# A change to a kernel

A Trainium2 kernel in raw Bass. Each change is traced through the code before it is run; then its result is given, and at the end why.

## The inputs

From the reference program:

~~~python
D_MODEL = 1024
BATCH = 1
SEQ = 256
DEPTH = 1
DEC_BATCH = 1
DEC_SEQ = 32
PAST_LEN = 256
CHUNK = 64
EPS = 1e-6
D_POOL = D_MODEL // 2
POOL_WINDOWS = (2, 4, 8, 16)
POOL_GROUPS = len(POOL_WINDOWS)
POOL_GW = D_POOL // POOL_GROUPS
POOL_OUT_GW = D_MODEL // POOL_GROUPS
POOL_PAD = max(POOL_WINDOWS) - 1
D_CONV = D_MODEL // 2
CONV_WIDTH = 31
CONV_PAD = CONV_WIDTH - 1
N_EXPERTS = 32
TOP_K = 4
D_FF = D_MODEL
SWIGLU_LIMIT = 7.0
SWIGLU_ALPHA = 1.702
D_IN = D_POOL + 2 * D_CONV
kernel_name = "hybrid_pool_conformer_moe_stream_step"
_drawn_inputs = setup_inputs
def setup_inputs(seed: int = 0) -> dict:
    key = jax.random.key(seed)
    ks = jax.random.split(key, 32)
    f32 = jnp.float32
    def nrm(k, shape, scale):
        return jax.random.normal(k, shape, f32) * scale
    D = D_MODEL
    return {
        "x_prompt": nrm(ks[0], (BATCH, SEQ, D), 1.0),
        "x_sample": nrm(ks[1], (DEC_BATCH, DEC_SEQ, D), 1.0),
        "state_pool": nrm(ks[2], (DEPTH, DEC_BATCH, POOL_PAD, D_POOL), 1.0),
        "state_conv": nrm(ks[3], (DEPTH, DEC_BATCH, CONV_PAD, D_CONV), 1.0),
        "c_prompt": nrm(ks[4], (BATCH, D), 1.0),
        "c_sample": nrm(ks[5], (DEC_BATCH, D), 1.0),
        "norm1_g": 1.0 + nrm(ks[6], (DEPTH, D), 0.02),
        "norm2_g": 1.0 + nrm(ks[7], (DEPTH, D), 0.02),
        "final_g": 1.0 + nrm(ks[8], (D,), 0.02),
        "w_ada": nrm(ks[9], (DEPTH, D, 6 * D), 0.3 * D ** -0.5),
        "b_ada": nrm(ks[10], (DEPTH, 6 * D), 0.02),
        "w_in": nrm(ks[11], (DEPTH, D, D_IN), D ** -0.5),
        "pool_w": nrm(ks[12], (DEPTH, POOL_GROUPS, POOL_GW, POOL_OUT_GW), POOL_GW ** -0.5),
        "pool_scale": 1.0 + nrm(ks[13], (DEPTH, D), 0.02),
        "conv_dw": nrm(ks[14], (DEPTH, CONV_WIDTH, D_CONV), CONV_WIDTH ** -0.5),
        "conv_b": nrm(ks[15], (DEPTH, D_CONV), 0.02),
        "conv_ln_g": 1.0 + nrm(ks[16], (DEPTH, D_CONV), 0.02),
        "conv_ln_b": nrm(ks[17], (DEPTH, D_CONV), 0.02),
        "conv_w_out": nrm(ks[18], (DEPTH, D_CONV, D), D_CONV ** -0.5),
        "gate_w": nrm(ks[19], (DEPTH, D, 2 * D), D ** -0.5),
        "gate_b": nrm(ks[20], (DEPTH, 2 * D), 0.02),
        "w_out": nrm(ks[21], (DEPTH, D, D), D ** -0.5),
        "router_w": nrm(ks[22], (DEPTH, D, N_EXPERTS), D ** -0.5),
        "router_b": nrm(ks[23], (DEPTH, N_EXPERTS), 0.01),
        "exp_w_gate": nrm(ks[24], (DEPTH, N_EXPERTS, D, D_FF), D ** -0.5),
        "exp_b_gate": nrm(ks[25], (DEPTH, N_EXPERTS, D_FF), 0.01),
        "exp_w_up": nrm(ks[26], (DEPTH, N_EXPERTS, D, D_FF), D ** -0.5),
        "exp_b_up": nrm(ks[27], (DEPTH, N_EXPERTS, D_FF), 0.01),
        "exp_w_down": nrm(ks[28], (DEPTH, N_EXPERTS, D_FF, D), D_FF ** -0.5),
        "exp_b_down": nrm(ks[29], (DEPTH, N_EXPERTS, D), 0.01),
    }
def setup_inputs(seed=0):
    import zlib
    import numpy as np
    out = dict(_drawn_inputs(seed))
    spreads = {}
    factors = {'state_pool': 3.946,
     'norm2_g': 4.665,
     'final_g': 8.887,
     'pool_scale': 7.116,
     'conv_b': 8.0,
     'conv_ln_g': 8.0,
     'conv_ln_b': 8.0,
     'gate_b': 8.0,
     'router_b': 4.356,
     'exp_b_gate': 31.609,
     'exp_b_up': 32.96,
     'exp_b_down': 64.0}
    for name, (base, spread) in spreads.items():
        noise = np.random.default_rng([zlib.crc32(name.encode()), seed]).standard_normal(out[name].shape)
        drawn = base * np.exp(spread * noise) if base else spread * noise
        out[name] = __import__('jax').numpy.asarray(drawn.astype(out[name].dtype))
    for name, factor in factors.items():
        out[name] = (out[name] * factor).astype(out[name].dtype)
    return out
~~~

## The kernel

This version passes the check below. Parts that the changes do not touch are left out, as marked.

~~~python
from contextlib import ExitStack
import concourse.bass as bass
from concourse import mybir
F32 = mybir.dt.float32
I32 = mybir.dt.int32
ALU = mybir.AluOpType
ACT = mybir.ActivationFunctionType
AX = mybir.AxisListType.X
P = 128
D = 1024
KD = D // P
NP_TOK, NS_TOK = 256, 32
TOK = NP_TOK + NS_TOK
TT = 3
ROWS = [P, P, NS_TOK]
EPS = 1e-6
WINDOWS = (2, 4, 8, 16)
POOL_PAD = max(WINDOWS) - 1
WIDTH = 31
CONV_PAD = WIDTH - 1
DC = D // 2
CT = DC // P
E = 32
TOPK = 4
LIMIT = 7.0
FAR = 3.4028234e38
ALPHA = 1.702
SLOTS = 64
MAX_ITEMS_E = -(-TOK // SLOTS)
MAX_ITEMS = E + TOPK * TOK // SLOTS
N_TAB = MAX_ITEMS + 2
HALF = 512
PSEG = [(POOL_PAD, 0, NP_TOK), (2 * POOL_PAD + NP_TOK, NP_TOK, NS_TOK)]
CSEG = [(CONV_PAD, 0, NP_TOK), (2 * CONV_PAD + NP_TOK, NP_TOK, NS_TOK)]
PEXT = TOK + 2 * POOL_PAD
CEXT = TOK + 2 * CONV_PAD
CW = CEXT - CONV_PAD
ARENA = 17660
EARLY_PAIR, LATE_PAIR = ARENA - 4096, 7168
RING = 12
SLOT = 2 * D
PIECES = 12
PAIRS = 8
PER_EXPERT = 6
FRONT = ([("scale", 0, j) for j in range(4)] + [("in", c, 0) for c in (4, 2)]
# ... lines 46 to 49 left out
N_FRONT = len(FRONT)
F_END = -(-N_FRONT // RING) * RING
USES = [len([f for f in range(N_FRONT) if f % RING == s and FRONT[f][0] != "none"]) for s in range(RING)]
CONV_SPLIT = 18
UNSHIFTED = 4
MEAN_AT, VAR_AT, STATES_AT = 6, 8, 10
ROUTED_COPIES = 8
COUNT_BANK, OWNER_BANK = 5, 2
C_N1, C_GB, C_PS, C_CB, C_LG, C_LB, N_COLS = 0, 8, 24, 32, 36, 40, 44
def build(nc, x_prompt, x_sample, state_pool, state_conv, c_prompt, c_sample, norm1_g, norm2_g, final_g,
# ... lines 60 to 62 left out
    with ExitStack() as ctx:
        def sb(name, shape, dt=F32):
            return ctx.enter_context(nc.sbuf_tensor(name, shape, dt))
        def sem(name):
            return ctx.enter_context(nc.semaphore(name))
        ring = sb("ring", [P, RING, SLOT])
        x = sb("x", [P, TT, D])
        h2 = sb("h2", [P, TT, D])
        ident = sb("ident", [P, P])
        upto = sb("upto", [P, P])
        ones = sb("ones", [P, P])
# ... lines 74 to 90 left out
        stat = sb("stat", [P, 32])
# ... lines 92 to 105 left out
        def view(start, *shape):
            n = 1
            for s in shape:
                n *= s
            a = arena[:, start:start + n]
            if len(shape) == 2:
                a = a.rearrange("p (a b) -> p a b", b=shape[1])
            return a
# ... lines 114 to 142 left out
        g2h = biases[:, 1, :].rearrange("p (a n) -> p a n", a=2)
        x2T = view(9216, KD, 2 * P)
        x2T_s = cT
        rw_g = [view(2048, KD, E), rw]
        junk = view(6400, HALF)
        junk2 = view(11776, HALF)
        ysb = view(2304, 2, HALF)
        xs = view(2304 + D, D // 4)
        xg = view(5376, HALF)
        xgT = view(5888, HALF)
        ohwT = view(6400, TT * P)
        gmin = view(0, HALF)
        gsig = view(512, HALF)
        ucl = view(1024, HALF)
        acts = view(1536, HALF)
        actT = view(4608, HALF)
        bias_down = view(11264, HALF)
        same_row = view(11264, P)
        y_s = h2[:, 2, 0:D // 4]
# ... lines 162 to 165 left out
        count = rt[0:E, 2, 0, 0:1]
        over = rt[0:E, 2, 1, 0:MAX_ITEMS_E]
        fgb = ring[:, 0, 0:D]
        fgq = ring[:, 0, D:D + D // 4]
        B_GATE, B_UP = slice(E, 2 * E), slice(2 * E, 3 * E)
        bias_rows = biases[:, 0, :]
        LOOKUP = slice(3 * E, 4 * E)
        routedT = biases[LOOKUP, 0, 0:2 * TOK].rearrange("p (a n) -> p a n", a=2)
        ybuf = h2
        ln_mean, ln_var = view(6912, CW), view(6912 + CW, CW)
        def slots(q, k):
            if q < RING:
                return ring[:, q:q + k, :].rearrange("p s n -> p (s n)")
            at = (EARLY_PAIR, LATE_PAIR)[(q - RING) // 2] + SLOT * (q % 2)
            return arena[:, at:at + SLOT * k]
        bank = [ctx.enter_context(nc.psum_tensor(f"bank{i}", [P, HALF], F32)) for i in range(8)]
# ... lines 182 to 202 left out
        fg_ld = sem("fg_ld")
# ... lines 204 to 260 left out
        sqrt_ready = sem("sqrt_ready")
        mean2 = sem("mean2")
# ... lines 263 to 309 left out
        y_ev = sem("y_ev")
        scat_mm = sem("scat_mm")
        scat_add = sem("scat_add")
        col_ready = sem("col_ready")
        ssq3 = sem("ssq3")
        last_mm = sem("last_mm")
        parts_ready = sem("parts_ready")
        parts_mm = sem("parts_mm")
        x3_ready = sem("x3_ready")
        y_ready = sem("y_ready")
        stored = sem("stored")
        mod_rows = nc.dram_tensor("mod_rows", (2, 2, 2 * D), F32, kind="Internal").ap()
        wada_v = w_ada[0].rearrange("(k p) n -> k p n", p=P)
# ... lines 323 to 332 left out
        def row_order(ap, j):
            return ap.rearrange("p (q j) -> p q j", j=4)[:, :, j]
        def half_rows(ap, hh):
            return ap.rearrange("p (h a x) -> p h a x", h=2, a=2)[:, :, hh, :]
        def blocks(ap):
            return ap.rearrange("p (b i r) -> p b r i", b=4, r=4)
        def square_moves(hh, s, u):
            src = xg[64 * hh + 32 * s:64 * hh + 32 * s + 32, :].rearrange("p (h u r j) -> p h u r j", h=2, u=2, r=4)[:, :, u, :, :]
            dst = xgT[64 * hh + 32 * u:64 * hh + 32 * u + 32, :].rearrange("p (h r s j) -> p h r s j", h=2, r=4, s=2)[:, :, :, s, :]
            return dst, src
# ... lines 343 to 358 left out
        def front_ready(eng, f):
            eng.wait_ge(slot_ld[f % RING], 16 * (f // RING + 1))
# ... lines 361 to 369 left out
        def last_bank(t, hh):
            return bank[(6, 3)[t] + hh][:, :]
        def quarter(rows_of_d, q):
            return rows_of_d[:, D // 4 * q:D // 4 * (q + 1)]
        def quadrant(buf, q):
            return buf[32 * q:32 * q + NS_TOK, 0:D // 4]
        block = ctx.enter_context(nc.Block())
        @block.sync
        def _(sp):
            for t in range(2):
                sp.dma_start(x[:, t, :], x_prompt[0, P * t:P * (t + 1), :]).then_inc(x_ld[t], 16)
            sp.dma_start(x[0:NS_TOK, 2, :], x_sample[0]).then_inc(x_ld[2], 16)
            for f in range(N_FRONT):
                if f >= RING:
                    sp.wait_ge(piece_used, f - RING + 1)
                if FRONT[f][0] != "none":
                    src, dst = front_piece(f)
                    sp.dma_start(dst, src).then_inc(slot_ld[f % RING], 16)
            def load(e, q):
                i, p = q % PER_EXPERT, q % PAIRS
                w = (wg_v, wu_v, wd_v)[i // 2]
                sp.dma_start(slots(2 * p, 2), w[e][:, i % 2, :]).then_inc(pair_ld[p], 16)
            def front_use(i):
                return max(f for f in range(N_FRONT) if f % RING in (2 * i, 2 * i + 1)) + 1
            order = sorted(range(PER_EXPERT), key=front_use)
            for i in order:
                if i == order[3]:
                    sp.wait_ge(act_c_ready, 1)
                    sp.wait_ge(cst_mm, 4)
                    sp.wait_ge(rows_out[1], 64)
                    load(1, PER_EXPERT)
                sp.wait_ge(piece_used, front_use(i))
                load(0, i)
            sp.wait_ge(logit_mm, TT)
            load(1, PER_EXPERT + 1)
            sp.wait_ge(base_ready, 1)
            def refill(g, qs):
                at = None
                for q in qs:
                    before, i = (q - PAIRS) // PER_EXPERT, (q - PAIRS) % PER_EXPERT
                    if i == 0 or at is None:
                        at = sp.value_load(base_i[0:1, bass.ds(g * 4 + (before + 1), 1)], min_val=1, max_val=MAX_ITEMS)
                    sp.wait_ge(piece_used, at * PIECES + (F_END - PIECES + 2 * i + 2))
                    load(g * 4 + q // PER_EXPERT, q)
            with sp.Fori(0, E // 4 - 1) as g:
                refill(g, range(PAIRS, PAIRS + 4 * PER_EXPERT))
            refill(E // 4 - 1, range(PAIRS, 4 * PER_EXPERT))
            at = sp.value_load(base_i[0:1, E - 1:E], min_val=E - 1, max_val=MAX_ITEMS)
            sp.wait_ge(piece_used, at * PIECES + (F_END - PIECES + PIECES))
            fg_row = final_g.rearrange("(a d) -> a d", a=1)
            sp.dma_start(fgb, fg_row.broadcast_to([P, D])).then_inc(fg_ld, 16)
            for q in range(4):
                sp.dma_start(fgq[32 * q:32 * q + 32, :], quarter(fg_row, q).broadcast_to([32, D // 4])).then_inc(fg_ld, 16)
            for t in range(2):
                sp.wait_ge(y_ready, t + 1)
                sp.dma_start(y_prompt[0, P * t:P * (t + 1), :], ybuf[:, t, :]).then_inc(stored, 16)
            sp.wait_ge(y_ready, TT)
            for q in range(4):
                sp.dma_start(quarter(y_sample[0], q), y_s[32 * q:32 * q + 32, :]).then_inc(stored, 16)
            sp.wait_ge(stored, 16 * (16 + 2 + 4))
        @block.gpsimd
        def _(pool):
            g = nc.gpsimd
            n = [0]
            def step(ins):
                n[0] += 1
                ins.then_inc(chain_p, 1)
                pool.wait_ge(chain_p, n[0])
            step(g.memset(ident[:, :], 0.0))
            g.affine_select(out=ident[:, :], in_=ident[:, :], compare_op=ALU.not_equal, fill=1.0, base=0,
                            pattern=[[-1, P]], channel_multiplier=1).then_inc(const, 1)
            g.memset(ones[:, :], 1.0).then_inc(const, 1)
            g.memset(cT[:, :, :], 0.0).then_inc(const, 1)
            step(g.memset(ada_sel[:, :, :], 0.0))
# ... lines 444 to 515 left out
        def _(act):
# ... lines 517 to 611 left out
            def spread(buf, b, at, done):
                for gg, r in ((0, P), (1, NS_TOK)):
                    act.dma_start(buf[0:r, gg, :], mod_rows[b][gg:gg + 1, D * at:D * (at + 1)].broadcast_to([r, D])) \
                        .then_inc(done, 16)
# ... lines 616 to 633 left out
            for at, src in ((B_GATE, exp_b_gate), (B_UP, exp_b_up)):
                act.dma_start(bias_rows[at, :], src[0]).then_inc(bias_ld, 16)
            a.activation(stat[:, 31:32], stat[:, 30:31], ACT.Sqrt)
            def root(t, count):
                a.activation(stat[0:ROWS[t], 4 + t:5 + t], stat[0:ROWS[t], t:t + 1], ACT.Sqrt, scale=1.0 / D,
                             bias=stat[0:ROWS[t], 11:12]).then_inc(sqrt_ready, 1)
            act.wait_ge(x2_ready, 1)
            a.activation(h2[0:NS_TOK, 2, :], x[0:NS_TOK, 2, :], ACT.Square, accum_out=stat[0:NS_TOK, 2:3]).then_inc(ssq2, 1)
            act.wait_ge(ssq2, 1)
            root(2, 1)
            for hh in range(2):
                cs = slice(HALF * hh, HALF * (hh + 1))
                act.wait_ge(x2_ready, 2 + hh)
                a.activation(h2[:, 0, cs], x[:, 0, cs], ACT.Square, accum_out=stat[:, 12 + hh:13 + hh]).then_inc(ssq2, 1)
                if hh == 0:
                    act.wait_ge(x2_turned, 2)
                    a.activation(x2T[:, 0:4, 0:P], bank[0][:, :].rearrange("p (k n) -> p k n", k=4), ACT.Copy).then_inc(x2T_act, 1)
            act.wait_ge(mean2, 2)
            root(0, 2)
            act.wait_ge(x2_ready, 4)
            a.activation(junk, x[:, 1, 0:HALF], ACT.Square, accum_out=stat[:, 14:15]).then_inc(ssq2, 1)
            act.wait_ge(x2_ready, 5)
            a.activation(junk2[:, 0:256], x[:, 1, HALF:HALF + 256], ACT.Square, accum_out=stat[:, 15:16]).then_inc(ssq2, 1)
            act.wait_ge(x2_turned, 4)
            a.activation(x2T[:, 0:4, P:2 * P], bank[0][:, :].rearrange("p (k n) -> p k n", k=4), ACT.Copy).then_inc(x2T_act, 1)
            act.wait_ge(x2_turned, 5)
            a.activation(x2T[:, 4:6, P:2 * P], bank[1][:, 0:256].rearrange("p (k n) -> p k n", k=2), ACT.Copy).then_inc(x2T_act, 1)
            act.wait_ge(x2_ready, 6)
            a.activation(junk2[:, 256:512], x[:, 1, HALF + 256:D], ACT.Square, accum_out=stat[:, 16:17]).then_inc(ssq2, 1)
            act.wait_ge(mean2, 3)
            root(1, 3)
            act.wait_ge(rstd1_ready, 1)
# ... lines 666 to 672 left out
            def move_squares():
                for s, u in ((0, 0), (1, 0), (0, 1), (1, 1)):
                    ins = a.activation(*square_moves(1, s, u), ACT.Copy)
                ins.then_inc(xgT_act, 1)
            act.wait_ge(xg_ev, 1)
            move_squares()
            act.wait_ge(h2_ready, TT)
            act.wait_ge(h2_last, 1)
            for q in range(4):
# ... lines 682 to 689 left out
                move_squares()
                act.wait_ge(lookup_mm, n + 1)
                act.wait_ge(scat_mm, n * 2 + 2)
                a.activation(ohwT[:, 0:TOK], bank[7][:, 0:TOK], ACT.Copy).then_inc(weight_ready, 1)
            act.wait_ge(ssq2, 6)
            a.activation(stat[:, 31:32], stat[:, 30:31], ACT.Sqrt)
            def last_root(t):
                act.wait_ge(mean2, 4 + t)
                a.activation(stat[:, 4 + t:5 + t], stat[:, 8 + t:9 + t], ACT.Sqrt).then_inc(sqrt_ready, 1)
            for t in range(2):
                for hh in range(2):
                    act.wait_ge(x3_ready, 2 * t + hh + 1)
                    a.activation(ring[:, 2 + t, HALF * hh:HALF * (hh + 1)], x[:, t, HALF * hh:HALF * (hh + 1)],
                                 ACT.Square, accum_out=stat[:, 18 + 3 * hh + t:19 + 3 * hh + t]).then_inc(ssq3, 1)
                    if t == 1 and hh == 0:
                        last_root(0)
            act.wait_ge(x3_ready, 5)
            a.activation(ring[:, 1, 0:D // 4], xs, ACT.Square, accum_out=stat[:, 20:21]).then_inc(parts_ready, 1)
            last_root(1)
            last_root(2)
        @block.vector
        def _(dve):
            v = nc.vector
            n = [0]
            def step(ins):
                n[0] += 1
                ins.then_inc(chain_v, 1)
                dve.wait_ge(chain_v, n[0])
            def rstd(sums, count):
                ins = v.tensor_scalar(stat[:, 8:11], sums, 1.0 / D, EPS, ALU.mult, ALU.add)
                ins.then_inc(mean2, 1)
                dve.wait_ge(sqrt_ready, count)
                step(v.reciprocal(stat[:, 4:7], stat[:, 4:7]))
            step(v.memset(stat[:, :], 0.0))
# ... lines 724 to 731 left out
            v.tensor_tensor(cT[:, :, 0:2], c_cols[:, :].rearrange("p (g k) -> p k g", g=2),
                            csig[:, :].rearrange("p (g k) -> p k g", g=2), ALU.mult).then_inc(cT_ready, 1)
            dve.wait_ge(ssq, TT)
            rstd(stat[:, 0:3], 1)
            for t in range(TT):
                r = ROWS[t]
                v.tensor_scalar(h2[0:r, t, :], x[0:r, t, :], stat[0:r, 4 + t:5 + t], None, ALU.mult).then_inc(xn_ready, 1)
            def untransposed(k):
                dve.wait_ge(xT, k + 1)
                v.tensor_copy(hS[:, k, :], bank[k % 4][:, 0:TOK]).then_inc(xT_ev, 1)
# ... lines 742 to 748 left out
            def columns(at):
                return bank[7][:, at:at + 16].rearrange("p (r j g) -> p j r g", r=4, j=2)
# ... lines 751 to 787 left out
            def glu(tiles):
                for c in tiles:
                    m_in = c + 2 if c < 2 else c + 4
                    dve.wait_ge(in_mm, m_in + 1)
                    dve.wait_ge(sig_ready, c + 1)
                    for c0, t0, m in CSEG:
                        ins = v.tensor_tensor(uc_ext[:, c, c0:c0 + m], bank[m_in % 4][:, t0:t0 + m],
                                              sig_g[:, c, t0:t0 + m], ALU.mult)
                    ins.then_inc(u_ready, 1)
# ... lines 797 to 853 left out
            def wide_cols(g):
                return bank[7][:, 0:32].rearrange("p (r q g) -> p q r g", r=4, q=4)[:, 0:2, :, g].unsqueeze(3).broadcast_to([P, 2, 4, E])
# ... lines 856 to 896 left out
            def add_output(r, t, cuts, after=0):
                if after:
                    dve.wait_ge(x2_ready, after)
                parts = [view(12288 + cs.start, cs.stop - cs.start)[0:r, :] for cs, _ in cuts]
                for part, (cs, src) in zip(parts, cuts):
                    v.tensor_tensor(part, src, g1b[0:r, t // 2, cs], ALU.mult).then_inc(wo_ev, 1)
                wo_reads[0] += len(cuts)
                dve.wait_ge(wo_ev, wo_reads[0])
                for part, (cs, _) in zip(parts, cuts):
                    ins = v.tensor_tensor(x[0:r, t, cs], x[0:r, t, cs], part, ALU.add)
                ins.then_inc(x2_ready, 1)
            def norm2(t):
                r, gg = ROWS[t], t // 2
                step(v.scalar_tensor_tensor(out=h2[0:r, t, :], in0=x[0:r, t, :], scalar=stat[0:r, 4 + t:5 + t],
                                            in1=a2b[0:r, gg, :], op0=ALU.mult, op1=ALU.mult))
                v.tensor_tensor(h2[0:r, t, :], h2[0:r, t, :], sh2b[0:r, gg, :], ALU.add).then_inc(h2_ready, 1)
            def choose(t, nth):
                r = ROWS[t]
                step(v.scalar_tensor_tensor(out=logit[0:r, t, :], in0=bank[6][0:r, E * t:E * (t + 1)],
                                            scalar=stat[0:r, 4 + t:5 + t], in1=cst[0:r, t // 2, :],
                                            op0=ALU.mult, op1=ALU.add))
                dve.sem_inc(logit_read, 1)
                step(v.max(top[0:r, t, :], logit[0:r, t, :]))
                v.tensor_scalar(rt[0:r, 4, t, :], logit[0:r, t, :], top[0:r, t, 0:1], None, ALU.subtract).then_inc(shifted, 1)
                step(v.memset(top[0:r, t, TOPK:8], FAR))
                step(v.match_replace(rt[0:r, 0, t, :], top[0:r, t, :], logit[0:r, t, :], -FAR))
                v.tensor_tensor(rt[0:r, 6, t, :], rt[0:r, 0, t, :], logit[0:r, t, :], ALU.not_equal).then_inc(sel_ready, 1)
                dve.wait_ge(sel_ready, nth)
            def first_slots(t, src):
                r = ROWS[t]
                return v.tensor_scalar(oh[0:r, t, :], slot_1[0:r, :], src[0:r, 0:1], rt[0:r, 6, t, 0:1], ALU.is_equal, ALU.mult)
            def ranked(t, src):
                r = ROWS[t]
                return v.tensor_tensor(routed[0:r, 0, t, 0:E], src[0:r, :], rt[0:r, 6, t, :], ALU.mult)
# ... lines 931 to 973 left out
            v.tensor_tensor(stat[:, 1:2], stat[:, 3:4], stat[:, 16:17], ALU.add).then_inc(mean2, 1)
            dve.wait_ge(sqrt_ready, 4)
            v.reciprocal(stat[:, 5:6], stat[:, 5:6]).then_inc(rstd1_ready, 1)
            dve.wait_ge(rstd1_ready, 1)
# ... lines 978 to 987 left out
            step(v.tensor_reduce(count, over, AX, ALU.add))
            v.tensor_scalar(count_b, ones[0:E, :], count, None, ALU.mult).then_inc(count_ready, 1)
            dve.wait_ge(table_mm, 4)
            v.tensor_copy(base_i[0:1, 1:E + 1], bank[COUNT_BANK][0:1, E:2 * E]).then_inc(base_ready, 1)
            v.tensor_scalar(begun[:, 1:N_TAB + 1], slot_no[0:E, 0:N_TAB], bank[COUNT_BANK][0:E, 2 * E:2 * E + 1], None,
                            ALU.is_ge).then_inc(begun_ready, 1)
            def turn_tokens(n_next):
                dve.wait_ge(xg_mm, n_next + 1)
                v.transpose(xg, blocks(bank[0][:, :])).then_inc(xg_ev, 1)
                dve.wait_ge(xg_ev, n_next + 1)
                for s, u in ((0, 0), (1, 0), (0, 1), (1, 1)):
                    ins = v.tensor_copy(*square_moves(0, s, u))
                ins.then_inc(xgT_dve, 1)
# ... lines 1001 to 1008 left out
            dve.wait_ge(owner_ready, 1)
            dve.wait_ge(exp_ready, TT)
            step(v.tensor_tensor(rt[:, 5, :, :], rt[:, 5, :, :], rt[:, 6, :, :], ALU.mult))
            step(v.tensor_reduce(stat[:, 24:27], rt[:, 5, :, :], AX, ALU.add))
# ... lines 1013 to 1021 left out
            for q in range(4):
                m = TT if q == 0 else 2
                for i in range(2):
                    at = TOK * i + 32 * q
                    dst = biases[LOOKUP, 0, at:at + P * m].rearrange("p (t n) -> p t n", t=m)[:, :, 0:32]
                    v.tensor_copy(dst, turned[32 * q:32 * q + 32, TT * i:TT * i + m, :]).then_inc(routedT_ready, 1)
            dve.wait_ge(routedT_ready, ROUTED_COPIES)
            dve.wait_ge(ohwT_zero, 1)
            v.tensor_copy(ohwT[0:E, 0:TOK], routedT[:, 1, :])
            v.tensor_copy(ohwT[SLOTS:SLOTS + E, 0:TOK], routedT[:, 1, :]).then_inc(ohwT_ev, 1)
            dve.wait_ge(spread_ld[2], 64)
            dve.wait_ge(bd_ld, 32)
            dve.wait_ge(h2_last, 1)
            for gg in range(2):
                ins = v.tensor_tensor(ysb[:, gg, :], bias_down, g2h[:, gg, :], ALU.mult)
            ins.then_inc(y_ev, 1)
            dve.wait_ge(y_ev, 1)
            step(v.tensor_tensor(same_row[:, 0:32], ident[:, 0:32], ident[:, 32:64], ALU.add))
            for q in (2, 3):
                step(v.tensor_tensor(same_row[:, 0:32], same_row[:, 0:32], ident[:, 32 * q:32 * q + 32], ALU.add))
            for q in (1, 2, 3):
                ins = v.tensor_copy(same_row[:, 32 * q:32 * q + 32], same_row[:, 0:32])
            ins.then_inc(same_made, 1)
            items = dve.value_load(base_i[0:1, E:E + 1], min_val=E, max_val=MAX_ITEMS)
            def one_hot():
                for t in range(TT):
                    ins = v.tensor_scalar(oh[:, t, :], slot_no[:, :], item_col[:, 0, t:t + 1], None, ALU.is_equal)
                ins.then_inc(oh_ready, 1)
            def add_back(tiles, count):
                dve.wait_ge(scat_mm, count)
                for t in tiles:
                    if t == 2:
                        ins = v.tensor_tensor(xs, xs, bank[5][:, 0:D // 4], ALU.add)
                        continue
                    for hh in range(2):
                        cs = slice(HALF * hh, HALF * (hh + 1))
                        ins = v.tensor_tensor(x[:, t, cs], x[:, t, cs], bank[6 + hh][:, :], ALU.add)
                ins.then_inc(scat_add, 1)
            dve.wait_ge(xs_ready, 1)
            with dve.Fori(0, items) as n_e:
# ... lines 1062 to 1085 left out
                turn_tokens(n_e + 1)
                dve.wait_ge(weight_ready, n_e + 1)
                v.scalar_tensor_tensor(out=ohwT[:, 0:TOK], in0=bank[6][:, 0:TOK], scalar=slot_first[:, bass.ds(n_e, 1)],
                                       in1=ohwT[:, 0:TOK], op0=ALU.is_equal, op1=ALU.mult).then_inc(ohwT_ev, 1)
                dve.wait_ge(y_mm, n_e + 1)
                for gg in range(2):
                    ins = v.tensor_tensor(ysb[:, gg, :], bank[5][:, :], g2h[:, gg, :], ALU.mult)
                ins.then_inc(y_ev, 1)
            dve.wait_ge(ssq2, 6)
            v.memset(stat[:, 18:24], 0.0)
            for t in range(2):
                for hh in range(2):
                    cs = slice(HALF * hh, HALF * (hh + 1))
                    dve.wait_ge(last_mm, 2 * t + hh + 1)
                    v.tensor_tensor(x[:, t, cs], x[:, t, cs], last_bank(t, hh), ALU.add).then_inc(x3_ready, 1)
            dve.wait_ge(last_mm, 5)
            v.tensor_tensor(xs, xs, bank[5][:, 0:D // 4], ALU.add).then_inc(x3_ready, 1)
            def last_mean(t, total):
                v.tensor_scalar(stat[:, 8 + t:9 + t], total, 1.0 / D, EPS, ALU.mult, ALU.add).then_inc(mean2, 1)
            def finish(t, out, src, gain):
                dve.wait_ge(sqrt_ready, 5 + t)
                step(v.reciprocal(stat[:, 4 + t:5 + t], stat[:, 4 + t:5 + t]))
                v.scalar_tensor_tensor(out=out, in0=src, scalar=stat[:, 4 + t:5 + t], in1=gain,
                                       op0=ALU.mult, op1=ALU.mult).then_inc(y_ready, 1)
            for t in range(2):
                dve.wait_ge(ssq3, 2 * t + 2)
                step(v.tensor_tensor(stat[:, t:t + 1], stat[:, 18 + t:19 + t], stat[:, 21 + t:22 + t], ALU.add))
                last_mean(t, stat[:, t:t + 1])
                if t == 0:
                    dve.wait_ge(fg_ld, 16 * 5)
                else:
                    dve.wait_ge(parts_mm, 1)
                    last_mean(2, bank[2][:, 0:1])
                finish(t, ybuf[:, t, :], x[:, t, :], fgb)
            finish(2, y_s, xs, fgq)
        @block.tensor
        def _(pe):
            mm, tr = nc.tensor.matmul, nc.tensor.transpose
            def keep_warm(count, out, src):
                for _ in range(count):
                    mm(out, ident[:, :], src, start=True, stop=True)
            def fill(count):
                for _ in range(count):
                    mm(bank[6][:, 0:P], ident[:, :], ones[:, :], start=True, stop=True)
            pe.wait_ge(const, 2)
            fill(9)
            pe.wait_ge(const, 4)
            pe.wait_ge(c_ld, 32)
            tr(bank[5][:, 0:2 * KD], c_stage[:, :], ident[0:2 * KD, 0:2 * KD]).then_inc(cT1, 1)
            def first_rows(row):
                for j in range(2):
                    mm(bank[4][32 * j:32 * j + 32, :], ada_sel[:, row + j, :], bada[:, :], start=True, stop=False,
                       skip_group_check=True)
            def first_half(kind, i):
                f = first_of[(kind, 0)] + i
                front_ready(pe, f)
                for odd in range(2):
                    for j in range(2):
                        q = 2 * odd + j
                        ins = mm(bank[4][32 * q:32 * q + 32, :], cT[:, 2 * i + odd, :], front_piece(f)[1][:, odd, HALF * j:HALF * (j + 1)],
                                 start=(i == 0 and odd == 1), stop=(i == 3), skip_group_check=True)
                if i == 3:
                    ins.then_inc(ada_mm, 1)
                elif kind == "scale":
                    ins.then_inc(piece_used, 1)
            def to_columns(w):
                pe.wait_ge(rows_ready, w + 1)
                for r in range(4):
                    ins = mm(bank[7][:, 16 * w + 4 * r:16 * w + 4 * r + 4], rows[:, w, P * r:P * (r + 1)],
                             pick.rearrange("p a b -> p (a b)"), start=True, stop=True)
                ins.then_inc(modT, 1)
            def turn_x(k):
                if k >= 4:
                    pe.wait_ge(xT_ev, k - 3)
                for t in range(TT):
                    r = ROWS[t]
                    ins = tr(bank[k % 4][:, P * t:P * t + r], h2[0:r, t, P * k:P * (k + 1)], ident[0:r, 0:r])
                ins.then_inc(xT, 1)
            pe.wait_ge(ada_ld, 16)
            first_rows(2)
            fill(3)
            pe.wait_ge(cT_ready, 1)
            first_half("scale", 0)
            fill(6)
            first_half("scale", 1)
            pe.wait_ge(c_cols_ready, 1)
            pe.wait_ge(cols_ld, 16 * 6)
            tr(bank[5][:, 0:N_COLS], stage[:, :], ident[0:N_COLS, 0:N_COLS]).then_inc(colT, 1)
            fill(3)
            pe.wait_ge(xn_ready, TT)
            for k in range(4):
                turn_x(k)
# ... lines 1178 to 1186 left out
            def modulation(b, out, ks, used_before=0):
                for k in ks:
                    f = ada_piece[(b, k)]
                    front_ready(pe, f)
                    for j in range(4):
                        ins = mm(out[32 * j:32 * j + 32, :], cT[:, k, :], ring[:, f % RING, HALF * j:HALF * (j + 1)],
                                 start=(k == 0), stop=(k == KD - 1), skip_group_check=True)
                        if k == ks[0] and j == 0 and used_before:
                            ins.then_inc(piece_used, used_before)
                    ins.then_inc(ada_mm if k == KD - 1 else piece_used, 1)
            for n in range(12):
                f = first_of[("in", (4, 2, 5, 3, 0, 1)[n // 2])]
                w = front_piece(f)[1]
                front_ready(pe, f)
                if n >= 4:
                    m = n - 4
                    if m in (0, 1, 4, 5):
                        pe.wait_ge(sig_ready, (m if m < 2 else m - 2) + 1)
                    elif m < 8:
                        pe.wait_ge(u_ready, (m - 2 if m < 4 else m - 4) + 1)
                if n == 0:
                    pe.wait_ge(xT_ev, KD - 1)
# ... lines 1209 to 1334 left out
            def piece(hh, k):
                f = first_of[("out", 0)] + 2 * hh + k // 4
                front_ready(pe, f)
                return front_piece(f)[1][:, k % 4, :]
            def out_part(dst, t, hh, c0, width, used_before=0, mid=None):
                for k in range(KD):
                    w = piece(hh, k)
                    ins = mm(dst, merged[:, k, P * t:P * t + ROWS[t]], w[:, c0:c0 + width], start=(k == 0), stop=(k == KD - 1))
                    if k == 0 and used_before:
                        ins.then_inc(piece_used, used_before)
                    if k == 3 and mid:
                        mid()
                ins.then_inc(wo_mm, 1)
            def turn(t, ks, dst):
                r = ROWS[t]
                for i, k in enumerate(ks):
                    ins = tr(dst[:, r * i:r * (i + 1)], x[0:r, t, P * k:P * (k + 1)], ident[0:r, 0:r])
                return ins
            def logits(t, ks):
                r = ROWS[t]
                for k in ks:
                    lhs = x2T[:, k, P * t:P * t + r] if t < 2 else x2T_s[:, k, :]
                    ins = mm(bank[6][0:r, E * t:E * (t + 1)], lhs, rw_g[t // 2][:, k, :], start=(k == 0), stop=(k == KD - 1),
                             skip_group_check=True)
                return ins
# ... lines 1360 to 1390 left out
            def early_ranks():
                pe.wait_ge(sel_ready, 2)
                counts = bank[COUNT_BANK]
                mm(counts[:, 0:E], upto[:, :], rt[:, 6, 0, :], start=True, stop=True)
                mm(counts[0:NS_TOK, 2 * E:3 * E], ones[:, 0:NS_TOK], rt[:, 6, 0, :], start=True, stop=False)
                mm(counts[0:NS_TOK, 2 * E:3 * E], upto[0:NS_TOK, 0:NS_TOK], rt[0:NS_TOK, 6, 2, :], start=False,
                   stop=True).then_inc(table_mm, 1)
                mm(bank[7][:, 0:E], ones[:, :], rt[:, 6, 0, :], start=True, stop=False, skip_group_check=True)
                mm(bank[7][:, 0:E], ones[0:NS_TOK, :], rt[0:NS_TOK, 6, 2, :], start=False, stop=False, skip_group_check=True)
# ... lines 1400 to 1412 left out
            def gather_tile(t, start, stop=False):
                for hh in range(2):
                    ins = mm(bank[0][64 * hh:64 * hh + 64, :], oh[:, t, :], half_rows(h2[:, t, :], hh),
                             start=start, stop=stop, skip_group_check=True)
                return ins
# ... lines 1418 to 1430 left out
            def gather(n_next, before_used):
                pe.wait_ge(oh_ready, n_next + 1)
                pe.wait_ge(xg_ev, n_next)
                for t in range(2):
                    ins = gather_tile(t, start=(t == 0))
                    if t == 0:
                        ins.then_inc(before_used, 1)
            def gather_end(n_next):
                pe.wait_ge(mine_ready, n_next + 1)
                pe.wait_ge(gate_read, n_next + 1)
                pe.wait_ge(up_read, n_next + 1)
                pe.wait_ge(scat_add, n_next * 2 + 1)
                pe.wait_ge(routedT_ready, ROUTED_COPIES)
                gather_strips(lookup=True).then_inc(xg_mm, 1)
            def product(out, lhs, g, j, c0, done, mid=None, before_used=None):
                for k in range(KD):
                    s = c0 + k // 2
                    if k % 4 == 0:
                        q = PER_EXPERT * j + s // 2
                        used = USES[2 * (q % PAIRS)] if 2 * (q % PAIRS) < RING else 0
                        pe.wait_ge(pair_ld[q % PAIRS], g * 48 + 16 * (used + q // PAIRS + 1))
                    w = slots((PIECES * j + s) % (2 * PAIRS), 1)
                    for hh in range(2):
                        ins = mm(out[64 * hh:64 * hh + 64, :], lhs(k), w[:, D * (k % 2) + HALF * hh:D * (k % 2) + HALF * (hh + 1)],
                                 start=(done is y_mm and k == 0), stop=(done is y_mm and k == KD - 1) or k == KD - 1,
                                 skip_group_check=True)
                        if k == 0 and hh == 0 and before_used:
                            ins.then_inc(before_used, 1)
                    if k % 2 and k != KD - 1:
                        ins.then_inc(piece_used, 1)
                    if k == 3 and mid:
                        mid()
                ins.then_inc(done, 1)
            def half_of(buf, k):
                return buf[:, P * (k % 4) + 64 * (k // 4):P * (k % 4) + 64 * (k // 4) + 64]
            def scatter_sample():
                for half in range(2):
                    for hh in range(2):
                        q = 2 * hh + half
                        ins = mm(bank[5][32 * q:32 * q + 32, 0:D // 4], ohwT[64 * hh:64 * hh + 64, 2 * P:TOK],
                                 ysb[64 * hh:64 * hh + 64, 1, D // 4 * half:D // 4 * (half + 1)], start=True, stop=True,
                                 skip_group_check=True)
                return ins
            def scatter(tiles, group, before_used=None):
                pe.wait_ge(scat_add, group + 1)
                for t in tiles:
                    if t == 2:
                        ins = scatter_sample()
                        continue
                    for hh in range(2):
                        ins = mm(bank[6 + hh][:, :], ohwT[64 * hh:64 * hh + 64, P * t:P * (t + 1)],
                                 ysb[64 * hh:64 * hh + 64, 0, :], start=True, stop=True, skip_group_check=True)
                        if hh == 0 and t == tiles[0] and before_used:
                            ins.then_inc(before_used, 1)
                ins.then_inc(scat_mm, 1)
# ... lines 1486 to 1498 left out
            pe.wait_ge(h2_last, 1)
            pe.wait_ge(oh_ready, 1)
            gather_tile(1, start=False, stop=True).then_inc(xg_mm, 1)
            pe.wait_ge(count_ready, 1)
            mm(bank[COUNT_BANK][:, E:2 * E], count_b, upto[0:E, 0:E], start=True, stop=True)
            mm(bank[COUNT_BANK][0:E, 2 * E:2 * E + 4], upto[0:E, 0:E], count_b[:, 0:4], start=True, stop=True).then_inc(table_mm, 1)
            pe.wait_ge(begun_ready, 1)
            owners = bank[OWNER_BANK]
            mm(owners[:, 128:128 + N_TAB], ones[0:E, :], begun[:, 1:N_TAB + 1], start=True, stop=True)
            mm(owners[:, 192:192 + N_TAB], ones[0:E, :], begun[:, 0:N_TAB], start=True, stop=True)
            mm(owners[:, 256:256 + N_TAB], count_b, begun[:, 1:N_TAB + 1], start=True, stop=True).then_inc(table_mm, 1)
            def item(n, g, j):
                pe.wait_ge(xgT_dve, n + 1)
                pe.wait_ge(xgT_act, n + 1)
                product(bank[3], lambda k: xgT[:, 64 * k:64 * k + 64], g, j, 0, gate_done, before_used=piece_used)
                pe.wait_ge(y_ev, n + 1)
                pe.wait_ge(ohwT_ev, n + 1)
                scatter((0, 2), n * 2, piece_used)
                product(bank[4], lambda k: xgT[:, 64 * k:64 * k + 64], g, j, 4, up_done, lambda: scatter((1,), n * 2 + 1))
                gather(n + 1, piece_used)
                pe.wait_ge(act_ready, n + 1)
                pe.wait_ge(actT_ev, n + 1)
                for q in range(4):
                    ins = tr(bank[2][:, P * q:P * (q + 1)], row_order(acts, q), ident[:, :])
                ins.then_inc(actT_mm, 1)
                gather_end(n + 1)
                pe.wait_ge(actT_ev, n + 2)
                pe.wait_ge(scat_add, n * 2 + 2)
                product(bank[5], lambda k: half_of(actT, k), g, j, 8, y_mm)
            pe.wait_ge(base_ready, 1)
            with pe.Fori(0, E // 4) as g:
                for j in range(4):
                    first_item = pe.value_load(base_i[0:1, bass.ds(g * 4 + j, 1)], min_val=0, max_val=MAX_ITEMS)
                    next_first = pe.value_load(base_i[0:1, bass.ds(g * 4 + (j + 1), 1)], min_val=1, max_val=MAX_ITEMS)
                    with pe.Fori(first_item, next_first) as n:
                        item(n, g, j)
            items = pe.value_load(base_i[0:1, E:E + 1], min_val=E, max_val=MAX_ITEMS)
            pe.wait_ge(y_ev, items + 1)
            pe.wait_ge(ohwT_ev, items + 1)
            pe.wait_ge(scat_add, items * 2 + 1)
            pe.wait_ge(up_read, items + 1)
            for t in range(2):
                for hh in range(2):
                    mm(last_bank(t, hh), ohwT[64 * hh:64 * hh + 64, P * t:P * (t + 1)], ysb[64 * hh:64 * hh + 64, 0, :],
                       start=True, stop=True, skip_group_check=True).then_inc(last_mm, 1)
            scatter_sample().then_inc(last_mm, 1)
            pe.wait_ge(same_made, 1)
            pe.wait_ge(parts_ready, 1)
            mm(bank[2][:, 0:4], same_row, stat[:, 20:24], start=True, stop=True).then_inc(parts_mm, 1)
_INS = ["x_prompt", "x_sample", "state_pool", "state_conv", "c_prompt", "c_sample", "norm1_g", "norm2_g", "final_g",
        "w_ada", "b_ada", "w_in", "pool_w", "pool_scale", "conv_dw", "conv_b", "conv_ln_g", "conv_ln_b", "conv_w_out",
        "gate_w", "gate_b", "w_out", "router_w", "router_b", "exp_w_gate", "exp_b_gate", "exp_w_up", "exp_b_up",
        "exp_w_down", "exp_b_down"]
_OUTS = [(1, 256, 1024), (1, 32, 1024), (1, 1, 15, 512), (1, 1, 30, 512), (1, 1, 15, 512), (1, 1, 30, 512)]
def kernel(**inputs):
# ... lines 1554 to 1559 left out
    for name in _INS:
        a = _np.ascontiguousarray(inputs[name])
        arrays[f"in_{name}"] = a
        args.append(nc.dram_tensor(f"in_{name}", a.shape, _mybir.dt.from_np(a.dtype), kind="ExternalInput").ap())
    for i, shape in enumerate(_OUTS):
        args.append(nc.dram_tensor(f"out_{i}", shape, _mybir.dt.float32, kind="ExternalOutput").ap())
# ... lines 1566 to 1569 left out
~~~

## The check

Each version is built for the chip and then run in the instruction-level simulator with its race detector on. The run must end, and the outputs must be finite and agree with the reference within bounds. A version can fail by a data race, a semaphore race, a deadlock, NaN or inf, wrong values, a read of memory that it has not written, or a refusal by the build. The simulator fills memory that was never written with NaN and refuses most reads of bytes that still belong to an earlier tile.

## Change 1, to the kernel above

~~~diff
--- before.py
+++ after.py
@@ -23,6 +23,7 @@
 E = 32
 TOPK = 4
 LIMIT = 7.0
+JUNK = 1
 FAR = 3.4028234e38
 ALPHA = 1.702
 SLOTS = 64
@@ -420,12 +421,13 @@
             sp.dma_start(fgb, fg_row.broadcast_to([P, D])).then_inc(fg_ld, 16)
             for q in range(4):
                 sp.dma_start(fgq[32 * q:32 * q + 32, :], quarter(fg_row, q).broadcast_to([32, D // 4])).then_inc(fg_ld, 16)
-            for t in range(2):
-                sp.wait_ge(y_ready, t + 1)
-                sp.dma_start(y_prompt[0, P * t:P * (t + 1), :], ybuf[:, t, :]).then_inc(stored, 16)
-            sp.wait_ge(y_ready, TT)
-            for q in range(4):
-                sp.dma_start(quarter(y_sample[0], q), y_s[32 * q:32 * q + 32, :]).then_inc(stored, 16)
+            for i, t in enumerate((0, 2, 1)):
+                sp.wait_ge(y_ready, i + 1)
+                if t == 2:
+                    for q in range(4):
+                        sp.dma_start(quarter(y_sample[0], q), y_s[32 * q:32 * q + 32, :]).then_inc(stored, 16)
+                else:
+                    sp.dma_start(y_prompt[0, P * t:P * (t + 1), :], ybuf[:, t, :]).then_inc(stored, 16)
             sp.wait_ge(stored, 16 * (16 + 2 + 4))
         @block.gpsimd
         def _(pool):
@@ -693,20 +695,21 @@
                 a.activation(ohwT[:, 0:TOK], bank[7][:, 0:TOK], ACT.Copy).then_inc(weight_ready, 1)
             act.wait_ge(ssq2, 6)
             a.activation(stat[:, 31:32], stat[:, 30:31], ACT.Sqrt)
-            def last_root(t):
-                act.wait_ge(mean2, 4 + t)
+            def last_root(t, nth):
+                act.wait_ge(mean2, 3 + nth)
                 a.activation(stat[:, 4 + t:5 + t], stat[:, 8 + t:9 + t], ACT.Sqrt).then_inc(sqrt_ready, 1)
-            for t in range(2):
+            def last_squares(t):
                 for hh in range(2):
-                    act.wait_ge(x3_ready, 2 * t + hh + 1)
-                    a.activation(ring[:, 2 + t, HALF * hh:HALF * (hh + 1)], x[:, t, HALF * hh:HALF * (hh + 1)],
+                    act.wait_ge(x3_ready, 3 * t + hh + 1)
+                    a.activation(ring[:, JUNK + t, HALF * hh:HALF * (hh + 1)], x[:, t, HALF * hh:HALF * (hh + 1)],
                                  ACT.Square, accum_out=stat[:, 18 + 3 * hh + t:19 + 3 * hh + t]).then_inc(ssq3, 1)
-                    if t == 1 and hh == 0:
-                        last_root(0)
-            act.wait_ge(x3_ready, 5)
-            a.activation(ring[:, 1, 0:D // 4], xs, ACT.Square, accum_out=stat[:, 20:21]).then_inc(parts_ready, 1)
-            last_root(1)
-            last_root(2)
+            last_squares(0)
+            act.wait_ge(x3_ready, 3)
+            a.activation(ring[:, JUNK + 2, 0:D // 4], xs, ACT.Square, accum_out=stat[:, 20:21]).then_inc(parts_ready, 1)
+            last_root(0, 1)
+            last_squares(1)
+            last_root(2, 2)
+            last_root(1, 3)
         @block.vector
         def _(dve):
             v = nc.vector
@@ -1033,9 +1036,8 @@
             dve.wait_ge(bd_ld, 32)
             dve.wait_ge(h2_last, 1)
             for gg in range(2):
-                ins = v.tensor_tensor(ysb[:, gg, :], bias_down, g2h[:, gg, :], ALU.mult)
-            ins.then_inc(y_ev, 1)
-            dve.wait_ge(y_ev, 1)
+                v.tensor_tensor(ysb[:, gg, :], bias_down, g2h[:, gg, :], ALU.mult).then_inc(y_ev, 1)
+            dve.wait_ge(y_ev, 2)
             step(v.tensor_tensor(same_row[:, 0:32], ident[:, 0:32], ident[:, 32:64], ALU.add))
             for q in (2, 3):
                 step(v.tensor_tensor(same_row[:, 0:32], same_row[:, 0:32], ident[:, 32 * q:32 * q + 32], ALU.add))
@@ -1089,44 +1091,43 @@
                                        in1=ohwT[:, 0:TOK], op0=ALU.is_equal, op1=ALU.mult).then_inc(ohwT_ev, 1)
                 dve.wait_ge(y_mm, n_e + 1)
                 for gg in range(2):
-                    ins = v.tensor_tensor(ysb[:, gg, :], bank[5][:, :], g2h[:, gg, :], ALU.mult)
-                ins.then_inc(y_ev, 1)
+                    v.tensor_tensor(ysb[:, gg, :], bank[5][:, :], g2h[:, gg, :], ALU.mult).then_inc(y_ev, 1)
             dve.wait_ge(ssq2, 6)
             v.memset(stat[:, 18:24], 0.0)
-            for t in range(2):
+            def last_add(t):
                 for hh in range(2):
                     cs = slice(HALF * hh, HALF * (hh + 1))
-                    dve.wait_ge(last_mm, 2 * t + hh + 1)
+                    dve.wait_ge(last_mm, 3 * t + hh + 1)
                     v.tensor_tensor(x[:, t, cs], x[:, t, cs], last_bank(t, hh), ALU.add).then_inc(x3_ready, 1)
-            dve.wait_ge(last_mm, 5)
+            last_add(0)
+            dve.wait_ge(last_mm, 3)
             v.tensor_tensor(xs, xs, bank[5][:, 0:D // 4], ALU.add).then_inc(x3_ready, 1)
+            last_add(1)
             def last_mean(t, total):
                 v.tensor_scalar(stat[:, 8 + t:9 + t], total, 1.0 / D, EPS, ALU.mult, ALU.add).then_inc(mean2, 1)
-            def finish(t, out, src, gain):
-                dve.wait_ge(sqrt_ready, 5 + t)
+            def tile_mean(t):
+                dve.wait_ge(ssq3, 2 * t + 2)
+                step(v.tensor_tensor(stat[:, t:t + 1], stat[:, 18 + t:19 + t], stat[:, 21 + t:22 + t], ALU.add))
+                last_mean(t, stat[:, t:t + 1])
+            def finish(t, nth, out, src, gain):
+                dve.wait_ge(sqrt_ready, 4 + nth)
                 step(v.reciprocal(stat[:, 4 + t:5 + t], stat[:, 4 + t:5 + t]))
                 v.scalar_tensor_tensor(out=out, in0=src, scalar=stat[:, 4 + t:5 + t], in1=gain,
                                        op0=ALU.mult, op1=ALU.mult).then_inc(y_ready, 1)
-            for t in range(2):
-                dve.wait_ge(ssq3, 2 * t + 2)
-                step(v.tensor_tensor(stat[:, t:t + 1], stat[:, 18 + t:19 + t], stat[:, 21 + t:22 + t], ALU.add))
-                last_mean(t, stat[:, t:t + 1])
-                if t == 0:
-                    dve.wait_ge(fg_ld, 16 * 5)
-                else:
-                    dve.wait_ge(parts_mm, 1)
-                    last_mean(2, bank[2][:, 0:1])
-                finish(t, ybuf[:, t, :], x[:, t, :], fgb)
-            finish(2, y_s, xs, fgq)
+            tile_mean(0)
+            dve.wait_ge(parts_mm, 1)
+            last_mean(2, bank[2][:, 0:1])
+            dve.wait_ge(fg_ld, 16 * 5)
+            finish(0, 1, ybuf[:, 0, :], x[:, 0, :], fgb)
+            tile_mean(1)
+            finish(2, 2, y_s, xs, fgq)
+            finish(1, 3, ybuf[:, 1, :], x[:, 1, :], fgb)
         @block.tensor
         def _(pe):
             mm, tr = nc.tensor.matmul, nc.tensor.transpose
-            def keep_warm(count, out, src):
+            def fill(count, out=bank[6]):
                 for _ in range(count):
-                    mm(out, ident[:, :], src, start=True, stop=True)
-            def fill(count):
-                for _ in range(count):
-                    mm(bank[6][:, 0:P], ident[:, :], ones[:, :], start=True, stop=True)
+                    mm(out[:, 0:P], ident[:, :], ones[:, :], start=True, stop=True)
             pe.wait_ge(const, 2)
             fill(9)
             pe.wait_ge(const, 4)
@@ -1165,6 +1166,7 @@
             first_rows(2)
             fill(3)
             pe.wait_ge(cT_ready, 1)
+            fill(4)
             first_half("scale", 0)
             fill(6)
             first_half("scale", 1)
@@ -1502,6 +1504,7 @@
             pe.wait_ge(count_ready, 1)
             mm(bank[COUNT_BANK][:, E:2 * E], count_b, upto[0:E, 0:E], start=True, stop=True)
             mm(bank[COUNT_BANK][0:E, 2 * E:2 * E + 4], upto[0:E, 0:E], count_b[:, 0:4], start=True, stop=True).then_inc(table_mm, 1)
+            fill(1, bank[1])
             pe.wait_ge(begun_ready, 1)
             owners = bank[OWNER_BANK]
             mm(owners[:, 128:128 + N_TAB], ones[0:E, :], begun[:, 1:N_TAB + 1], start=True, stop=True)
@@ -1511,7 +1514,7 @@
                 pe.wait_ge(xgT_dve, n + 1)
                 pe.wait_ge(xgT_act, n + 1)
                 product(bank[3], lambda k: xgT[:, 64 * k:64 * k + 64], g, j, 0, gate_done, before_used=piece_used)
-                pe.wait_ge(y_ev, n + 1)
+                pe.wait_ge(y_ev, n * 2 + 2)
                 pe.wait_ge(ohwT_ev, n + 1)
                 scatter((0, 2), n * 2, piece_used)
                 product(bank[4], lambda k: xgT[:, 64 * k:64 * k + 64], g, j, 4, up_done, lambda: scatter((1,), n * 2 + 1))
@@ -1525,6 +1528,7 @@
                 pe.wait_ge(actT_ev, n + 2)
                 pe.wait_ge(scat_add, n * 2 + 2)
                 product(bank[5], lambda k: half_of(actT, k), g, j, 8, y_mm)
+            fill(4, bank[1])
             pe.wait_ge(base_ready, 1)
             with pe.Fori(0, E // 4) as g:
                 for j in range(4):
@@ -1533,15 +1537,18 @@
                     with pe.Fori(first_item, next_first) as n:
                         item(n, g, j)
             items = pe.value_load(base_i[0:1, E:E + 1], min_val=E, max_val=MAX_ITEMS)
-            pe.wait_ge(y_ev, items + 1)
+            pe.wait_ge(y_ev, items * 2 + 1)
             pe.wait_ge(ohwT_ev, items + 1)
             pe.wait_ge(scat_add, items * 2 + 1)
             pe.wait_ge(up_read, items + 1)
-            for t in range(2):
+            for t in (0, 2, 1):
+                if t == 2:
+                    pe.wait_ge(y_ev, items * 2 + 2)
+                    scatter_sample().then_inc(last_mm, 1)
+                    continue
                 for hh in range(2):
                     mm(last_bank(t, hh), ohwT[64 * hh:64 * hh + 64, P * t:P * (t + 1)], ysb[64 * hh:64 * hh + 64, 0, :],
                        start=True, stop=True, skip_group_check=True).then_inc(last_mm, 1)
-            scatter_sample().then_inc(last_mm, 1)
             pe.wait_ge(same_made, 1)
             pe.wait_ge(parts_ready, 1)
             mm(bank[2][:, 0:4], same_row, stat[:, 20:24], start=True, stop=True).then_inc(parts_mm, 1)
~~~

### Trace

1. The diff, hunk by hunk.
 - `JUNK = 1` is a new constant, a ring slot index.
 - sp stores tiles in order 0, 2, 1, on `y_ready` 1, 2, 3.
 - ACT: `last_root(t, nth)` and `last_squares(t)`, in order squares 0, xs square, root 0, squares 1, root 2, root 1. The scratch outputs move to ring slots 1, 2 and 3. `stat`, `ssq3`, `parts_ready`, `mean2` and `sqrt_ready` are touched.
 - DVE prologue and loop: `y_ev` is raised once per half of `ysb`, so twice per item.
 - DVE tail: the adds, means and finishes are reordered, with new counts on `last_mm`, `x3_ready`, `mean2`, `sqrt_ready`.
 - PE: `keep_warm` removed, `fill` takes a bank, fills added on banks 6 and 1, `y_ev` waits doubled, last scatters ordered 0, 2, 1.

2. Does `y_ev` still match? The prologue gives 2, and item n's end gives 2n+4. Item 0 waits for 2, item 1 for 4, and item 31 for 64, which is the value after item 30. After `items` items the total is 2·items+2. The tail waits for 2·items+1, which is the last `ysb[:, 0, :]`, the half read by the t = 0 products. It then waits for 2·items+2 before `scatter_sample`, which reads `ysb[:, 1, :]` and overwrites bank 5. DVE has then finished reading bank 5, so no bank conflict arises there. Only DVE increments `y_ev` in the printed lines; any waiter in the left-out ACT or gpsimd lines is not visible.

3. The last PE products: t = 0 gives `last_mm` 1, 2; the sample gives 3; t = 1 gives 4, 5. DVE `last_add(0)` waits 1, 2, then 3, then `3 * 1 + hh + 1` = 4, 5. `x3_ready` follows with 1, 2, 3, 4, 5, and ACT waits 1, 2, then 3, then 4, 5. Banks: t = 0 takes 6 and 7, after `scat_add` 2·items+1; t = 1 takes 3 and 4, after `up_read`; these banks have the same guards as before. The counts agree.

4. `mean2` stands at 3 before the tail, as `root(1, 3)` shows. `tile_mean(0)` makes it 4, `last_mean(2, ...)` 5, `tile_mean(1)` 6. ACT waits 3+1, 3+2, 3+3 for tiles 0, 2, 1. `sqrt_ready` starts at 4 and goes to 5, 6, 7 in the order 0, 2, 1; `finish` waits 4+nth = 5, 6, 7 in the same order. `ssq3` is 2 after tile 0 and 4 after tile 1, matching `2 * t + 2`. `y_ready` 1, 2, 3 stands for tiles 0, 2, 1, which is the order sp stores.

5. Can the tail stop? DVE waits `parts_mm` 1; PE gives it after `parts_ready` 1; ACT gives that after `x3_ready` 3, before its first `last_root`. DVE has already issued every x3 add and needs nothing else from ACT first except `ssq3` 2, which precedes the xs square. Then root 0 needs `mean2` 4, already given. The chain is free of a cycle.

6. Do the scratch slots clash? `fgb` and `fgq` lie in ring slot 0, columns 0 to 1279. Slots 1 to 3 belong to pairs 0 and 1. Expert 31 has j = 3, q = 18 to 23, pairs 2 to 7; pairs 0 and 1 were last read by expert 30 (q = 16, 17). PE waited for those loads and reads them before the tail products that lead to `x3_ready` 1. The ACT writes are therefore ordered after them.

7. Which `stat` columns are written, and who reads them? The accumulators are `18 + 3 * hh + t`: tile 0 writes columns 18 and 21, tile 1 writes 19 and 22, and xs writes 20. The PE product is `mm(bank[2][:, 0:4], same_row, stat[:, 20:24], ...)`, so it reads columns 20, 21, 22 and 23, although only result column 0 is used. Its guard is `pe.wait_ge(parts_ready, 1)`. Before the change, the xs square came after both tiles' squares, so `parts_ready` also stood behind the write of column 22. Now it comes after `last_squares(0)` only.

8. Is the write of column 22 ordered against that read by some other path? ACT after the xs square does `last_root(0, 1)`, waiting `mean2` 4, and `last_squares(1)`, whose hh = 1 part waits `x3_ready` 5. DVE raises `x3_ready` 5 in `last_add(1)` and `mean2` 4 in `tile_mean(0)`, both before its own `dve.wait_ge(parts_mm, 1)`. Neither depends on the PE product. From PE's side, `last_mm` 5 precedes the product, so it says nothing about its end; only `parts_mm` does, and ACT receives nothing derived from it until `last_root(2, 2)` on `mean2` 5, after the squares. PE in turn waits on nothing that follows the hh = 1 square. The read of `stat[:, 22:23]` by PE and its write by ACT's `accum_out` are unordered both ways. The architecture page of the Trainium skill says that engines run in parallel and synchronize only through semaphores, and calls unsynchronized access to the same memory a real hazard.

9. Would the numbers suffer? Column 22 affects only `bank[2][:, 2:3]`, which nobody reads; `last_mean(2, bank[2][:, 0:1])` is right. The column was cleared by `v.memset(stat[:, 18:24], 0.0)`, so it is finite. The result is correct, but the two accesses still touch the same bytes without order, and the race detector is on.

10. Remaining places. The memset precedes the DVE adds behind `x3_ready` 1. `fill(4)` after `cT_ready` writes bank 6 alongside the earlier fills, before the printed uses of that bank. The fills on bank 1 come after the printed reads of bank 1 for `x2T`, which the router products needed; left-out lines may use bank 1 and `keep_warm`, and gather_strips is unseen. Nothing printed shows a conflict there.

11. Weighing: all counts close and no deadlock appears. The finding is the four-column read of `stat[:, 20:24]` against ACT's later accumulator write to column 22, which no semaphore orders. The forecast is a data race, reported in the tail of the run.

Verdict before the run: it fails with a data race (chance of passing: 7 in 100).

### Result

The version failed with a data race.

~~~text
RaceCondition: Single-core race (core 0)
WRITE(stat) without proper synchronization with prior op READ(stat) which is PE instruction #3076, but this WRITE is only synchronized with PE instructions through #3075.
Prior Instruction I-3278 :  PE Matmult wait:S[parts_ready]>=1 out=[dt.float32@bank2_set:[[512, 128], [1, 4]]] in=[dt.float32@stat_set+20:[[32, 128], [1, 4]], dt.float32@arena_set+11264:[[17660, 128], [1, 128]]] start_tensor_calc=True stop_tensor_calc=True tile_size=(128, 128) tile_position=(0, 0)  update:S[parts_mm]++1
Current Instruction I-933 : ACT Activation wait:S[x3_ready]>=5 out=[dt.float32@ring_set+4608:[[24576, 128], [1, 512]], dt.float32@stat_set+22:[[32, 128], [1, 1]]] in=[dt.float32@x_set+1536:[[3072, 128], [1, 512]], 0, 1, 0] func=ActivationFunctionType.Square  update:S[ssq3]++1
~~~

## Trying a fix

Steps 7 and 8 found this fault: PE #3076 reads `stat+20`, four columns, while ACT I-933 writes `stat+22` behind `x3_ready` 5. The repair must keep tile 1's sums outside 20 to 23; columns 18 and 19 do so, retaining the order and the read's width.

~~~diff
--- before.py
+++ after.py
@@ -703,5 +703,5 @@
                     act.wait_ge(x3_ready, 3 * t + hh + 1)
                     a.activation(ring[:, JUNK + t, HALF * hh:HALF * (hh + 1)], x[:, t, HALF * hh:HALF * (hh + 1)],
-                                 ACT.Square, accum_out=stat[:, 18 + 3 * hh + t:19 + 3 * hh + t]).then_inc(ssq3, 1)
+                                 ACT.Square, accum_out=stat[:, 21 - 3 * t + hh:22 - 3 * t + hh]).then_inc(ssq3, 1)
             last_squares(0)
             act.wait_ge(x3_ready, 3)
@@ -1108,5 +1108,5 @@
             def tile_mean(t):
                 dve.wait_ge(ssq3, 2 * t + 2)
-                step(v.tensor_tensor(stat[:, t:t + 1], stat[:, 18 + t:19 + t], stat[:, 21 + t:22 + t], ALU.add))
+                step(v.tensor_tensor(stat[:, t:t + 1], stat[:, 21 - 3 * t:22 - 3 * t], stat[:, 22 - 3 * t:23 - 3 * t], ALU.add))
                 last_mean(t, stat[:, t:t + 1])
             def finish(t, nth, out, src, gain):
~~~

Tile 0 now uses columns 21 and 22, both written before the xs square raises `parts_ready`. Tile 1 uses 18 and 19, which PE does not read, and 23 keeps its zero. `tile_mean` adds the same pairs, and no semaphore count changes. The main risk is a fault after the stopped write, in the last roots, finishes or stores; their printed counts for tiles 0, 2, 1 agree, so a pass is likely. Chance of passing: 93 in 100.

The patched version passed the check.

The run confirms that the two column edits clear the reported race and that no later fault stops the check; the patched version was not run on a chip. The patch cures the fault: PE still reads four columns, but none that ACT writes afterwards. It adds no wait, gives up no overlap and keeps the new tile order. The try says that the repair must move tile 1's sums, which is stricter than the rule: by the code, keeping column 22 out of PE's read, or ordering ACT's write after that read, would also part the two accesses. The two edits passed together and neither was tested alone.

## Why change 1 failed

The deciding rule, from the message, is that a write must be synchronized with the earlier read of the same bytes. Before the change, the xs square stood after both tiles' squares in ACT's order, so `parts_ready` came behind the write of column 22 and the wide read was safe.

By the code a chip would get right values even from the failing version: `stat` is the moving operand, column 22 feeds only `bank[2][:, 2:3]`, and only `bank[2][:, 0:1]` is read (not run on a chip).

The trace in hindsight. Steps 7 and 8 decided it, and they hold. Recounted: `y_ev` 2n+4 after item n, `mean2` 4, 5, 6, `sqrt_ready` 5, 6, 7, and `last_mm` 5 all hold. Step 2 left possible `y_ev` waiters in unprinted ACT and gpsimd lines open, and step 10 left unprinted uses of bank 1 and `gather_strips` open. The failing run stopped before its end and does not settle them all. The patched version keeps the doubled `y_ev` counts and the bank 1 fills, so its pass settles both for the checker. Step 9's claim of correct values rests on the code, not on a run.

To carry over. When a reordering moves a semaphore increment ahead of other writes, check the full width of every operand read behind it, including columns whose results are discarded, against the writes that now come later.
